# A change to a kernel

A Trainium2 kernel in raw Bass. Each change is traced through the code before it is run; then its result is given, and at the end why.

## The inputs

From the reference program:

~~~python
D_MODEL = 1024
BATCH = 1
SEQ = 512
DEPTH = 2
GRID_W = 64
CTX_LEN = 256
N_MIXERS = 2
N_FNET_LAYERS = (DEPTH + 1) // 2
N_RWKV_LAYERS = DEPTH // 2
N_VRES_LAYERS = N_RWKV_LAYERS - 1
FNET_GROUPS = 4
FNET_GROUP_DIM = D_MODEL // FNET_GROUPS
HEAD_SIZE = 64
N_HEADS = D_MODEL // HEAD_SIZE
D_DECAY_LORA = 64
D_AAA_LORA = 64
D_MV_LORA = 32
D_GATE_LORA = 128
N_DIRS = 2
N_EXPERTS = 16
D_EXPERT = 1024
CAPACITY_FACTOR = 2
NORM_EPS = 1e-6
LNX_EPS = 64e-5
HEAD_DIM = 64
N_GROUP_HEADS = 4
GROUP_WIDTH = N_GROUP_HEADS * HEAD_DIM
MIX_WIDTH = 4 * GROUP_WIDTH
MLA_Q_RANK = 256
MLA_KV_RANK = 128
MLA_NOPE = 64
MLA_ROPE = 32
MLA_V = 64
SWA_KV_HEADS = 2
SWA_WINDOW = 128
IDX_HEADS = 8
IDX_DIM = 32
DSA_TOPK = 256
FOX_HEADS = 4
D_FF = 4 * D_MODEL
ROPE_THETA = 10000.0
Q_BLOCK = 128
EPS = 1e-6
IN_WIDTH = sum(IN_SPLITS)
_drawn_inputs = setup_inputs
def setup_inputs(seed=0):
    out = dict(first_inputs(seed))
    for name, value in second_inputs(seed + 1).items():
        if name != "x":
            out[name + "_2"] = value
    return out
def setup_inputs(seed=0):
    import zlib
    import numpy as np
    out = dict(_drawn_inputs(seed))
    spreads = {}
    factors = {'ada_b': 3.033,
     'fnet_bo': 7.535,
     'rw_w1': 3.38,
     'rw_w2': 3.361,
     'rw_lnx_b': 8.0,
     'mla_q_norm_2': 8.0,
     'mla_kv_norm_2': 5.794,
     'swa_sinks_2': 8.0,
     'fox_b_f_2': 3.88}
    for name, (base, spread) in spreads.items():
        noise = np.random.default_rng([zlib.crc32(name.encode()), seed]).standard_normal(out[name].shape)
        drawn = base * np.exp(spread * noise) if base else spread * noise
        out[name] = __import__('jax').numpy.asarray(drawn.astype(out[name].dtype))
    for name, factor in factors.items():
        out[name] = (out[name] * factor).astype(out[name].dtype)
    return out
~~~

## The kernel

This version passes the check below. Parts that the changes do not touch are left out, as marked.

~~~python
import concourse.bass as bass
from concourse import mybir
from contextlib import ExitStack, contextmanager
import itertools
import math
import numpy as np
D = 1024
KT = D // 128
NX, NC = 512, 256
NE = 16
CAPX, CAPC = 2 * NX // NE, 2 * NC // NE
FILL = CAPX + CAPC
# ... lines 13 to 18 left out
CH, GC = 64, 4
NCH, NCX = (NX + NC) // CH, NX // CH
# ... lines 21 to 26 left out
_n = 0
for _name, _w in [("c", 16), ("ada_b", 96), ("norm_g", 32), ("fnet_bo", 8), ("final_g", 8), ("mix", 48),
                  ("rwp", 81), ("router", 256), ("layer2", 54), ("final2", 8)]:
# ... lines 30 to 33 left out
_n = 0
for _name, _w in [("ident", 128), ("ones", 128), ("headones", 128), ("iota_row", CAPX), ("rows", 6),
                  ("chunk", 780), ("level", 12 * CH), ("strict", 2 * CH), ("incl", 2 * CH),
                   ("eye2", CH)]:
# ... lines 38 to 41 left out
_n = 0
for _name, _w in [("cos64", 512), ("sin64", 512), ("cos32", 512), ("sin32", 512), ("rot64", 128), ("rot32", 128),
                  ("causal", 896), ("hide", 256), ("upto", 896)]:
# ... lines 45 to 48 left out
_n = 0
for _name, _w in [("C", 2 * 129), ("S", 2 * 128), ("cx", 2 * 257), ("cc", 129), ("sx", 2 * 255), ("sc", 127), ("alt", 386), ("w128", 1024)]:
    FN[_name] = (_n, _n + _w)
    _n += _w
assert _n <= 4096
# ... lines 54 to 56 left out
    "layer": dict(slab=24, filled=8, fed=0, asked=1, answered=0, nd=32, na=18, np=2),
    "ada": dict(slab=3, filled=3, fed=0, asked=0, answered=0),
}
# ... lines 60 to 98 stand in the diff
    if _k == "pre":
        RK_READ[_name] = {(4, 7)[_rest[1]]: [("act", (("pw", "pwc")[_rest[1]], _rest[0]))],
                          (5, 3)[_rest[1]]: [("act", (("pa", "pac")[_rest[1]], _rest[0]))]}
    elif _k == "z":
        RK_READ[_name] = {6: [("dve", _name)]} if _rest[1] < 11 else {}
# ... lines 104 to 110 stand in the diff
        RK_READ[_name] = {}
    elif _k == "sb":
        RK_READ[_name] = {_b: [("act", ("nt",) + _rest), ("act", ("ba",) + _rest)] for _b in (4, 5)}
    elif _k == "sk":
# ... lines 115 to 121 stand in the diff
        _by = {"mean": ("dve", ("cen",)), "gate": ("dve", ("res",)), "x0": ("lvd", ("T", _rest[0], 0, _rest[-1]) if _k == "x0" else ())}
        _by.update({_q: ("dve", _name) for _q in ("ar", "bonus")})
        RK_READ[_name] = {RK_BANK[_k][_rest[-1] if _rest else 0]: [_by.get(_k, ("act", _name))]}
RK_FREE, _last = {}, {}
for _before in (1, 0):
    for _name in RK_PE:
        RK_FREE[_name] = {_b: [(_e, _s, _was - _before) for _e, _s in _steps] for _b in RK_READ[_name] if _b in _last
                          for _was, _steps in [_last[_b]]}
        for _b, _steps in RK_READ[_name].items():
# ... lines 131 to 169 left out
for _j, _name in enumerate(AT_PE):
    _k = _name[0]
    _b = {"L": _name[-1], "T": 4 + _name[-1] % 2 if _k == "T" else 0, "A": 6, "OT": 7}.get(_k, _j % 8)
# ... lines 173 to 175 left out
    if _name in (("uq", 2), ("uq", 3)):
# ... lines 177 to 185 left out
    def next(self, *name):
        at = place_in(self.order, name)
        n, self.last = at - self.last, at
        assert n > 0, name
        return n
    def one(self, *name):
        n = self.next(*name)
        assert n == 1, name
        return n
# ... lines 195 to 201 left out
    def at(self, more=0):
# ... lines 203 to 248 left out
    def next(self, name):
        self.t[name].n += 1
        return self.t[name].at()
# ... lines 252 to 273 left out
        at = self.slot()
# ... lines 275 to 290 left out
def build(nc, slabs_d, vecs_d, tabs1_d, tabs2_d, aux_d, lora_d, x_d, ctx_d, out_d, kv_d):
# ... lines 292 to 296 left out
    with stack:
        def sb(name, shape):
            return stack.enter_context(nc.sbuf_tensor(name, shape, f32))
        def sem(name):
            return stack.enter_context(nc.semaphore(name))
# ... lines 302 to 309 left out
        work = sb("work", [128, WORK])
        PB = stack.enter_context(nc.psum_tensor("bank", [128, 8, 512], f32))
# ... lines 312 to 314 left out
        rk_pe, rk_dve, rk_act, rk_pool = (sem(n) for n in ("rk_pe", "rk_dve", "rk_act", "rk_pool"))
# ... lines 316 to 335 left out
        def cut(whole, at, *shape):
            n = math.prod(shape)
            v = whole[:, at:at + n]
            if len(shape) == 2:
                v = v.rearrange("p (a b) -> p a b", a=shape[0])
            if len(shape) == 3:
                v = v.rearrange("p (a b c) -> p a b c", a=shape[0], b=shape[1])
            return v
# ... lines 344 to 384 left out
        aff = aff_wide[:, :, 0:NE]
# ... lines 386 to 403 left out
        index_float, gate = sb("index_float", [CAPX, 2])[:, :], sb("gate", [128, 1])[:, :]
# ... lines 405 to 435 left out
        vtile, o = cut(work, o, 768), o + 768
        wa2, o = cut(work, o, 256), o + 256
        g2p, o = cut(work, o, 128), o + 128
        Y, o = cut(work, o, NX), o + NX
        Yc, o = cut(work, o, NX), o + NX
        sqs, o = cut(work, o, NX), o + NX
# ... lines 442 to 444 left out
        pp, o = cut(work, o, 10), o + 10
        lnx, o = cut(work, o, 2), o + 2
        lnxn, o = cut(work, o, 2), o + 2
# ... lines 448 to 450 left out
        bd, o = cut(work, o, 768), o + 768
        kd, o = cut(work, o, 768), o + 768
        kn, o = cut(work, o, 768), o + 768
# ... lines 454 to 459 left out
        for names in (NT, MT, MT):
            names.append(cut(work, o, NCH, CH))
# ... lines 462 to 464 left out
        XX, o = cut(work, o, 2, NCH, CH), o + 2 * 768
        NL, o = cut(work, o, NCH, CH), o + 768
# ... lines 467 to 473 stand in the diff
        hxf, hcf, rcf = flat(hx), flat(hc), flat(resc)
        E0 = ADA_SLABS + FNET_SLABS + LATE_SLABS + NE * EXPERT_SLABS + LATEST_SLABS
        ring_a, ring_b = (flat(ring[(E0 + q) % RING]) for q in (6, 5))
        BK, AM, QB, QK, BKQ = [], [], [], [], []
        for z in (hxf, ring_a):
            o = 0
            for names, *shape in ((BK, NCH, 2 * CH), (AM, NCH, 2 * CH), (QB, NCX, CH), (QK, NCX, CH)):
# ... lines 481 to 506 left out
        S, o = cut(work, o, HEADS, NX), o + HEADS * NX
# ... lines 508 to 557 left out
        OT = hx
# ... lines 559 to 602 left out
        def rk_done(engine, p, *name):
            order = {"pe": RK_PE, "dve": RK_DVE, "act": RK_ACT, "pool": RK_POOL}[engine]
            return {"pe": rk_pe, "dve": rk_dve, "act": rk_act, "pool": rk_pool}[engine], rk_count(order, p, name)
# ... lines 606 to 608 left out
        def rk_bank(*name):
            return P[list(RK_READ[name])[0]]
        def score_banks(name):
            b = {"sb": 4, "sk": 0}[name]
            return PB[:, b:b + 2, :].rearrange("p x n -> p (x n)")
        def factor_copies(name, kind):
            b, at = {"sb": 4, "sk": 0}[name], {"key": 128, "a": 384}[kind]
            return PB[:, b:b + 2, at:at + 128].rearrange("p x (c n) -> p x c n", c=2)
# ... lines 617 to 624 stand in the diff
        FIRST_PRE = (P[6], P[7]), (P[4], P[5])
        lv_dve, lv_act, lv_pool = (sem(n) for n in ("lv_dve", "lv_act", "lv_pool"))
        block = stack.enter_context(nc.Block())
        @block.sync
        def _(sp):
            sp.dma_start(vecs[:, :], vecs_d).then_inc(tables_loaded, 16)
            sp.dma_start(tabs1[:, :], tabs1_d).then_inc(tables_loaded, 16)
            sp.dma_start(resx[:, :, :], x_d.rearrange("(k p) t -> p k t", p=128)).then_inc(tables_loaded, 16)
            sp.dma_start(resc[:, :, :], ctx_d.rearrange("(k p) t -> p k t", p=128)).then_inc(tables_loaded, 16)
            def load(n, first=None):
                sp.dma_start(flat(ring[n % RING]), slabs_d[n] if first is None else slabs_d[first]).then_inc(slab_loaded[n % RING], 16)
            def load_six(n, first):
                at = n % (2 * RING)
                sp.dma_start(K.ring[at].rearrange("p a b -> p (a b)") if at >= RING else flat(ring[at]), slabs_d[first]).then_inc(slab_loaded[at], 16)
            def single(first, last, apart):
                for n in range(first, last):
                    sp.wait_ge(slab_used, n + 1 - apart)
                    load(n + RING)
            def experts(l, first, apart):
                ahead = RING if l == 0 else 2 * RING
                others = {1: ("act", "g0"), 3: ("dve", "hid0"), 5: ("act", "g1"), 7: ("dve", "hid1"), 10: ("dve", "ys0"), 11: ("dve", "ys1")}
                def pair(i, last=False):
                    by_pe = 0
                    for q in range(12):
                        if q in others:
                            engine, step = others[q]
                            if engine == "act":
                                sp.wait_ge(ex_drained_act, ex_act(l, i, step))
                            else:
                                sp.wait_ge(ex_drained, ex_dve(l, i, step))
# ... lines 655 to 675 left out
            def load_keys(p):
                sp.dma_start(ktile, kv_d[0, p]).then_inc(k_loaded, 16)
                sp.dma_start(wa2, lora_d[p, :, 0:256]).then_inc(k_loaded, 16)
            single(m0, r0 + 3, 48)
            sp.wait_ge(kv_staged, 1)
            sp.dma_start(kv_d[0, 0:KT].rearrange("q p t -> p q t"), Kst).then_inc(kv_stored, 16)
            sp.dma_start(kv_d[0, KT], Kst[:, KT - 1, :]).then_inc(kv_stored, 16)
            single(r0 + 3, r0 + 4, 48)
            sp.wait_ge(kv_stored, 32)
            load_keys(0)
            single(r0 + 4, r0 + 5, 48)
            sp.wait_ge(kv_staged, 2)
            sp.dma_start(kv_d[1, 0:KT].rearrange("q p t -> p q t"), Vst).then_inc(kv_stored, 16)
            sp.dma_start(kv_d[1, KT], Vst[:, KT - 1, :]).then_inc(kv_stored, 16)
            sp.wait_ge(kv_stored, 64)
            def load_values(p):
                sp.dma_start(vtile, kv_d[1, p]).then_inc(v_loaded, 16)
            def load_gate(p):
                sp.dma_start(g2p, lora_d[p, :, 256:384]).then_inc(g_loaded, 16)
            load_values(0)
            load_gate(0)
# ... lines 697 to 706 stand in the diff
            for loaded, n in ((k_loaded, 32), (v_loaded, 16), (g_loaded, 16)):
                sp.wait_ge(loaded, n * (KT + 1))
# ... lines 709 to 714 left out
        def _(pe):
# ... lines 716 to 820 left out
            for pair in range(2):
                for i, (src, at, n, part, _) in enumerate(FN_TILES):
# ... lines 823 to 826 left out
                    for q in range(2):
                        for k in range(2):
                            kt = 4 * pair + 2 * q + k
# ... lines 830 to 879 left out
            def moe(l, ctx):
# ... lines 881 to 951 left out
                def experts(i, by_dma=False):
# ... lines 953 to 1053 left out
                    for half in range(2):
# ... lines 1055 to 1067 left out
                        if ctx:
                            ba, bb = bank(f"sc{half}a"), bank(f"sc{half}b")
# ... lines 1070 to 1144 left out
            def turned_inverse(p, d, b, values=None):
# ... lines 1146 to 1148 left out
                for q, c in enumerate(chunks(b)):
                    m = turn2(out[:, q * CH:(q + 1) * CH], NT[d][:, c, :])
                    if values is not None:
                        mv = values_in(other, d, values, q)
# ... lines 1153 to 1177 left out
            def head_sums(p, name, x, engine, step):
                out, = banks(p, name, after=[(engine, 0) + step])
                mm(out[:, :], headones, x, 0, 1).then_inc(rk_pe, rk.next(name))
            def gate_product(p):
                pe.wait_ge(g_loaded, p * 16 + 16)
                out, = banks(p, "gate", after=[("act", 0, "var")])
                mm(out[:, :], g2p, HG, 0, 1).then_inc(rk_pe, rk.next("gate"))
# ... lines 1185 to 1189 left out
            def last_values(p, d, b):
# ... lines 1191 to 1193 left out
                m.then_inc(rk_pe, rk.one("mv", d, b))
# ... lines 1195 to 1198 left out
            def looped_levels(p, d):
# ... lines 1200 to 1202 left out
                with pe.Fori(0, LOOPED) as i:
                    for g in range(2):
# ... lines 1205 to 1208 left out
                        level_products(level_banks("HT", g), TL, NT[d], g).then_inc(rk_pe, 1)
# ... lines 1210 to 1212 left out
            def last_level(p, d, g):
                banks(p, "HT", d, LOOPED, g, after=[("lvd", 0, "T", d, LOOPED, g), ("lva", 0, "HT", d, LOOPED, g)])
                level_products(level_banks("last", g), TL, NT[d], g).then_inc(rk_pe, rk.one("HT", d, LOOPED, g))
            def chain(p, d, j):
                c = CHAIN[d][j]
                out = banks(p, "z", d, j, after=[("dve", d, "zi", d) if j == 1 else ("dve", 0, "z", d, j - 1)]
                             + [("dve", d, "yf", 1 - d)] * (j == GC))
                if c >= GC:
                    m = heads2(P[7][:, CH * (c - GC):CH * (c - GC + 1)], Z[d], Rt[d][:, c - GC, :])
# ... lines 1222 to 1228 stand in the diff
                for q, c in enumerate(chunks(b)):
                    odd, at = c % 2, 256 * q - 64 * (c % 2)
                    if b:
                        factors = arx[d][:, c // 2 - GC // 2, 2 * odd:2 * odd + 3, :]
                        a = arx[d][:, c // 2 - GC // 2, 3 * odd, :]
                    else:
                        factors, a = arc[d][:, c // 2, odd:odd + 2, :], arc[d][:, c // 2, 2 * odd, :]
                    def places(out):
                        if b:
                            return out[:, at:at + 192].rearrange("p (m n) -> p m n", m=3)
                        if odd:
                            return out[:, at:at + 128].rearrange("p (m n) -> p m n", m=2)
                        return out[:, at:at + 256].rearrange("p (m n) -> p m n", m=2)[:, :, 0:CH]
                    heads2(places(outb), bd[:, c * CH:(c + 1) * CH], factors)
# ... lines 1243 to 1248 stand in the diff
                out, = banks(p, "wu", d, b, after=[("lvd", 0, "T", d, LEVELS, int(b > 0)), ("act", 0, "mv", d, b)])
                for q, c in enumerate(chunks(b)):
                    m = heads2(out[:, q * 128:(q + 1) * 128], XT[:, c, :], AM[d][:, c, :])
                m.then_inc(rk_pe, rk.one("wu", d, b))
# ... lines 1253 to 1257 left out
            def chunk_products(p, d, b, beside=None):
# ... lines 1259 to 1269 left out
                m.then_inc(rk_pe, rk.one("ar", d, b))
                if beside is not None:
                    mo.then_inc(rk_pe, rk.one("kv", d, beside))
            def chunk_sums(p, d, b, beside=None):
                outs = [P[n] for n in RK_READ["kv", d, b]]
                pe.wait_ge(*rk_done("pe", p, "kv", d, b))
# ... lines 1276 to 1319 left out
            pe.wait_ge(*rk_done("act", -1, *RK_ACT[-1]))
            pe.wait_ge(*rk_done("dve", -1, *RK_DVE[-1]))
            for p in range(KT):
                for d in range(2):
                    a = 1 - d
                    steps = iter(range(1, NCH))
# ... lines 1326 to 1367 stand in the diff
                    chunk_products(p, d, 2)
                    chunk_sums(p, d, 2)
                assert rk.rest() == 0
            pe.wait_ge(*rk_done("dve", KT - 1, *RK_DVE[-1]))
            pe.wait_ge(*rk_done("act", KT - 1, *RK_ACT[-1]))
            for j in range(1, NCH):
                chain(KT, 1, j)
# ... lines 1375 to 1381 left out
            pe.wait_ge(*rk_done("dve", KT, "res"))
# ... lines 1383 to 1412 left out
            with me.loop("layer", 2) as l:
# ... lines 1414 to 1472 left out
                def times_values(u, h):
# ... lines 1474 to 1477 left out
                    vt, vc = values(v, h)
# ... lines 1479 to 1655 left out
        def _(act):
# ... lines 1657 to 1795 left out
                act.activation(kn, ktile, ACT.Square, scale=pp[:, 4:5]).then_inc(rk_act, rk.next("kq"))
            def sigmoids(p, d):
                act.wait_ge(*(rk_done("dve", p, "pp") if d == 0 else rk_done("pool", p - 1, "dec", 0, 2)))
                for h, (names, lo, hi) in enumerate(((("pw", "pa"), GC, NCH), (("pwc", "pac"), 0, GC))):
                    n = (hi - lo) * CH
                    act.wait_ge(*rk_done("pe", p, "pre", d, h))
                    bw, ba = (P[b] for b in RK_READ["pre", d, h]) if p >= 0 else FIRST_PRE[h]
                    act.activation(lw65[:, lo:hi, 1:65], bw[:, 0:n].rearrange(CHUNKED, c=hi - lo), ACT.Sigmoid, bias=pp[:, d:d + 1]).then_inc(rk_act, rk.next(names[0], d))
                    act.activation(bd[:, lo * CH:hi * CH], ba[:, 0:n], ACT.Sigmoid, bias=pp[:, 2 + d:3 + d]).then_inc(rk_act, rk.next(names[1], d))
            def key_factors(p, d):
                act.wait_ge(*rk_done("act", p, "pac", d))
                act.activation(kd, bd, ACT.Identity, bias=pp[:, 9:10], scale=pp[:, 5:6]).then_inc(rk_act, rk.next("ka", d))
# ... lines 1808 to 1814 left out
            def key_roots(p):
                act.wait_ge(*rk_done("act", p, "kn", 1))
                act.activation(kn, kn, ACT.Exp, scale=-0.5).then_inc(rk_act, rk.next("kr"))
            def variance_logs(p):
                logs(p, sqs, rk_bank("var")[:, :], eps[:, 1:2], 1.0 / CH, "var")
            def variance_roots(p):
                act.wait_ge(*rk_done("act", p, "var"))
                act.activation(sqs, sqs, ACT.Exp, scale=-0.5).then_inc(rk_act, rk.next("rs"))
# ... lines 1823 to 1825 left out
            def affine(p):
                act.wait_ge(*rk_done("dve", p, "yn"))
                act.activation(Yc, Yc, ACT.Identity, bias=lnx[:, 1:2], scale=lnx[:, 0:1]).then_inc(rk_act, rk.next("aff"))
            def scanned(d):
                return (Lx65[:, :, 1:65], Lx65[:, :, 0:64]) if d == 0 else (Rev65[:, :, 0:64], Rev65[:, :, 1:65])
            def inverse_decays(p, d):
                act.wait_ge(*rk_done("dve", p, "scan", d))
                act.activation(E3.rearrange(CHUNKED, c=NCH), scanned(d)[0], ACT.Exp, scale=-DECAY).then_inc(rk_act, rk.next("e3", d))
            def earlier_decays(p, d):
                act.wait_ge(*rk_done("dve", p, "scan", d))
                act.activation(lw65[:, :, 1:65], scanned(d)[1], ACT.Exp, scale=DECAY).then_inc(rk_act, rk.next("elw", d))
            def own_decays(p, d):
                act.wait_ge(*rk_done("dve", p, "scan", d))
                act.activation(Ex.rearrange(CHUNKED, c=NCX), scanned(d)[0][:, GC:NCH, :], ACT.Exp, scale=DECAY)
                act.activation(ETa[d].unsqueeze(2), Lx65[:, :, 64:65], ACT.Exp, scale=DECAY).then_inc(rk_act, rk.next("exps", d))
            def score_copy(p, d, b):
                p3 = score_banks("sb").rearrange(CHUNKED, c=GC)
                if b:
                    act.wait_ge(*rk_done("pe", p, "sb", d, b))
                    act.activation(QB[d][:, GC * b - GC:GC * b, :], p3[:, :, CH:128], ACT.Copy, scale=-1.0)
                copied(p, NT[d][:, GC * b:GC * b + GC, :], p3[:, :, 0:CH], "nt", d, b, scale=-1.0)
            def factors_turned(p, d, b):
                cs_ = slice(GC * b, GC * b + GC)
                act.wait_ge(*rk_done("pe", p, "sb", d, b))
                act.activation(BK[d][:, cs_, 0:CH].rearrange(PAIRED, i=2), factor_copies("sb", "key"), ACT.Copy, scale=-1.0)
                copied(p, AM[d][:, cs_, 0:CH].rearrange(PAIRED, i=2), factor_copies("sb", "a"), "ba", d, b)
            def inverse_copy(p, d, b):
                copied(p, WU[:, GC * b:GC * b + GC, :], ONE(rk_bank("wu", d, b)[:, :]), "wu", d, b, scale=0.5)
            def level_copies(p, d, l):
                for g in range(2):
                    act.wait_ge(*rk_done("pe", p, "L", d, l - 1, g))
                    act.activation(by_halves(NT[d], g), level_banks("HT", g), ACT.Copy).then_inc(lv_act, 1)
# ... lines 1858 to 1872 stand in the diff
                    dst = Rx[:, 1 + f, :] if what == "r" else {"k": Kst, "v": Vst}[what][:, f, at:at + n]
                    taken += 1
# ... lines 1875 to 1884 left out
            for p in range(KT):
                for d in range(2):
# ... lines 1887 to 1919 stand in the diff
                    inverse_copy(p, d, 2)
                    score_copy(p, a, 2)
# ... lines 1922 to 2075 left out
        def _(v):
# ... lines 2077 to 2089 left out
            def bc(x, *shape):
# ... lines 2091 to 2383 left out
                v.tensor_scalar(column(9), column(5), -1.0, 1.0, ALU.mult, ALU.add).then_inc(rk_dve, rk.next("pp"))
            def totals(p, d):
                v.wait_ge(*rk_done("act", p - 1 if d == 0 else p, "exps", d))
                v.tensor_copy(ETd[d], ETa[d]).then_inc(rk_dve, rk.one("et", d))
            def first_step(p, d, b):
                v.wait_ge(*rk_done("pe", p, "x0", d, b))
                v.tensor_tensor(TL[:, GC * b:GC * b + GC, :], rk_bank("x0", d, b)[:, 0:256].rearrange(CHUNKED, c=GC),
                                bc(levels[:, 1 - d, 0, :].unsqueeze(1), 128, GC, CH), ALU.mult).then_inc(lv_dve, 1)
# ... lines 2392 to 2399 left out
            def chain(p, d, j):
                v.wait_ge(*rk_done("pe", p, "z", d, j))
                if j < NCH - 1:
                    c = CHAIN[d][j]
                    v.scalar_tensor_tensor(Z[d], rk_bank("z", d, j)[:, 0:CH], ETd[d][:, c:c + 1], Bc[d][:, c, :], ALU.mult, ALU.add).then_inc(rk_dve, rk.next("z", d, j))
                else:
                    v.tensor_tensor(Y, Y, P[7][:, :], ALU.add).then_inc(rk_dve, rk.next("yf", d))
            def scan(p, d):
# ... lines 2408 to 2415 left out
                v.scalar_tensor_tensor(kn, ktile, column(4), kn, ALU.mult, ALU.mult).then_inc(rk_dve, rk.next("kkn"))
            def decayed_sums(p, d):
                v.wait_ge(*rk_done("act", p, "elw", d))
                v.wait_ge(*rk_done("dve", p if d == 0 else p - 1, "kkn"))
                out, keys = arx[d][:, :, 0:4:3, :], kn[:, NC:768].rearrange("p (q i n) -> p q i n", i=2, n=CH)
                v.tensor_tensor(out, keys, lw65[:, GC:NCH, 1:65].rearrange(PAIRED, i=2), ALU.mult)
            def decayed_context(p, d):
                out, keys = arc[d][:, :, 0:3:2, :], kn[:, 0:NC].rearrange("p (q i n) -> p q i n", i=2, n=CH)
                v.tensor_tensor(out, keys, lw65[:, 0:GC, 1:65].rearrange(PAIRED, i=2), ALU.mult).then_inc(rk_dve, rk.next("ara", d))
# ... lines 2425 to 2428 left out
            def weighted_keys(p):
                v.wait_ge(*rk_done("pool", p, "ksm", 1))
                v.scalar_tensor_tensor(ksr, ksum, column(6), r_of(p + 1), ALU.mult, ALU.mult).then_inc(rk_dve, rk.one("ksr"))
            def masked_scores(p, d, b):
                cs_, xb = slice(GC * b, GC * b + GC), slice(GC * b - GC, GC * b)
                incl_d = bc(tab("incl")[:, d * CH:(d + 1) * CH].unsqueeze(1), 128, GC, CH)
                v.wait_ge(*rk_done("pe", p, "sk", d, b))
# ... lines 2436 to 2438 left out
                v.tensor_tensor(MT[d][:, cs_, :], p3[:, :, 0:CH], bc(tab("strict")[:, d * CH:(d + 1) * CH].unsqueeze(1), 128, GC, CH), ALU.mult).then_inc(rk_dve, rk.next("mt", d, b))
            def turned_keys(p, d, b):
                cs_ = slice(GC * b, GC * b + GC)
                v.wait_ge(*rk_done("pe", p, "sk", d, b))
                v.tensor_copy(BK[d][:, cs_, CH:128].rearrange(PAIRED, i=2), factor_copies("sk", "key")).then_inc(rk_dve, rk.next("kt", d, b))
            def centred(p):
                v.wait_ge(*rk_done("pe", p, "mean"))
                v.scalar_tensor_tensor(Yc, rk_bank("mean")[:, :], -1.0 / CH, Y, ALU.mult, ALU.add).then_inc(rk_dve, rk.next("cen"))
            def normed(p):
                v.wait_ge(*rk_done("act", p, "rs"))
# ... lines 2449 to 2462 stand in the diff
                p3 = rk_bank("ar", d, b)[:, :].rearrange(CHUNKED, c=GC)
                if b:
                    v.tensor_tensor(Rt[d][:, xb, :].rearrange(PAIRED, i=2), p3[:, :, CH:128].rearrange(PAIRED, i=2),
                                    arx[d][:, 2 * b - 2:2 * b, 1:5:3, :], ALU.add)
                v.tensor_tensor(At[d][:, cs_, :], p3[:, :, 0:CH], bc(eye2.unsqueeze(1), 128, GC, CH), ALU.add).then_inc(rk_dve, rk.one("ar", d, b))
            def additions(p, d, b):
                cs_ = slice(GC * b, GC * b + GC)
                v.wait_ge(*rk_done("pe", p, "bc", d, b))
                p3 = rk_bank("kv", d, b)[:, 0:256].rearrange(CHUNKED, c=GC)
                v.tensor_tensor(Bc[d][:, cs_, :], p3, bc(ETd[d][:, cs_].unsqueeze(2), 128, GC, CH), ALU.mult).then_inc(rk_dve, rk.one("bc", d, b))
                if b:
                    v.wait_ge(*rk_done("pe", p, "y", d, b))
                    p2 = P[list(RK_READ["kv", d, b])[1]][:, 0:256]
                    y = Y[:, 256 * (b - 1):256 * b]
                    if d == 0:
                        v.tensor_copy(y, p2).then_inc(rk_dve, rk.one("y", d, b))
                    else:
                        v.tensor_tensor(y, y, p2, ALU.add).then_inc(rk_dve, rk.one("y", d, b))
            def first_state(p, d):
                v.wait_ge(*rk_done("dve", p, "bc", d, 2))
                v.tensor_copy(Z[d], Bc[d][:, CHAIN[d][0], :]).then_inc(rk_dve, rk.one("zi", d))
            for turn, (what, half) in enumerate(WIDE):
                for k in range(KT):
# ... lines 2486 to 2504 left out
                    if (what, half, k) == ("r", 1, 3):
                        identities()
                        decayed_sums(-1, 0)
                        decayed_context(-1, 0)
# ... lines 2509 to 2515 stand in the diff
                masked_scores(-1, 0, b)
                turned_keys(-1, 0, b)
            v.drain().then_inc(rk_dve, rk.rest())
            for p in range(KT):
                for d in range(2):
# ... lines 2521 to 2524 left out
                    steps = iter(range(1, NCH))
                    first_step(p, d, 0)
                    chain(p, a, next(steps))
# ... lines 2528 to 2578 stand in the diff
                chain(KT, 1, j)
            centred(KT)
            normed(KT)
            with_bonus(KT)
            gated(KT)
            v.wait_ge(*rk_done("pool", KT - 1, "dec", 0, 2))
# ... lines 2585 to 2597 left out
            def pair_added(sq, squared, k):
                v.wait_ge(squared, k + 2)
                v.tensor_tensor(sq[:, k, :], sq[:, k, :], sq[:, k + 1, :], ALU.add).then_inc(final_added, 1)
# ... lines 2601 to 2808 left out
        def _(pool):
# ... lines 2810 to 2875 left out
            rk = Steps(RK_POOL)
            def masked_scores(p, d, b):
                xb = slice(GC * b - GC, GC * b)
                pool.wait_ge(*rk_done("act", p, "nt", d, b))
                pool.tensor_tensor(QB[d][:, xb, :], QB[d][:, xb, :], tab("incl")[:, d * CH:(d + 1) * CH].unsqueeze(1).to_broadcast([128, GC, CH]),
                                   ALU.mult).then_inc(rk_pool, rk.next("qm", d, b))
# ... lines 2882 to 2894 stand in the diff
                    pool.wait_ge(*rk_done("act", p, "e3", d))
# ... lines 2896 to 2901 stand in the diff
                                       Ex[:, 256 * b - 256:256 * b].rearrange(halves, i=2, n=CH), ALU.mult)
                pool.tensor_tensor(bd[:, cs_], bd[:, cs_], E3[:, cs_], ALU.mult)
                pool.tensor_tensor(kd[:, cs_], kd[:, cs_], E3[:, cs_], ALU.mult).then_inc(rk_pool, rk.next("dec", d, b))
            def unit_scores(p, d, b):
                cs_ = slice(GC * b, GC * b + GC)
                pool.wait_ge(*rk_done("act", p, "nt", d, b))
                pool.tensor_tensor(NT[d][:, cs_, :], NT[d][:, cs_, :], tab("strict")[:, d * CH:(d + 1) * CH].unsqueeze(1).to_broadcast([128, GC, CH]), ALU.mult)
                pool.drain()
# ... lines 2910 to 2917 stand in the diff
                for d in range(2):
                    before = p - 1 if d == 0 else p
# ... lines 2920 to 3031 left out
        for j, at in enumerate(range(0, a.shape[0], 128)):
# ... lines 3033 to 3038 left out
    for name, T, at in (("x", 512, 0), ("c", 256, 257)):
# ... lines 3040 to 3046 left out
def lay_out(i):
# ... lines 3048 to 3107 left out
    kv = np.concatenate([np.arange(128 * h, 128 * h + 64) for h in range(4)] + [np.arange(128 * h + 64, 128 * h + 128) for h in range(4)])
# ... lines 3109 to 3143 left out
def kernel(**inputs):
# ... lines 3145 to 3152 left out
    kv = nc.dram_tensor("kv", (2, KT + 1, 128, 768), _mybir.dt.float32, kind="Internal").ap()
# ... lines 3154 to 3156 left out
~~~

## The check

Each version is built for the chip and then run in the instruction-level simulator with its race detector on. The run must end, and the outputs must be finite and agree with the reference within bounds. A version can fail by a data race, a semaphore race, a deadlock, NaN or inf, wrong values, a read of memory that it has not written, or a refusal by the build. The simulator fills memory that was never written with NaN and refuses most reads of bytes that still belong to an earlier tile.

## Change 1, to the kernel above

~~~diff
--- before.py
+++ after.py
@@ -60,39 +60,36 @@
 RK_PE, RK_DVE, RK_ACT, RK_POOL = [], [], [], []
 LV_DVE, LV_ACT, LV_POOL = [], [], []
 LEVELS, LOOPED = 6, 5
-EARLY = (4, 5)
 for _d in range(2):
     _a = 1 - _d
     _zs = iter([("z", _a, _j) for _j in range(1, NCH)])
     _z = lambda n=1: [next(_zs) for _ in range(n)]
     RK_PE += [("vt", 0), ("vt", 1)] if _d == 0 else []
-    RK_PE += [("x0", _d, 0), ("pre", _a, 0), ("pre", _a, 1)] + _z() + [("x0", _d, 1), ("mv", _d, 0)] + _z()
-    RK_PE += [("x0", _d, 2), ("mv", _d, 1)] + _z() + [("mv", _d, 2)] + _z()
-    RK_PE += [("kn", 0)] + _z() + [("kn", 1), ("var",)] if _d else []
+    RK_PE += [("x0", _d, 0)] + _z() + [("pre", _a, 0), ("pre", _a, 1), ("x0", _d, 1), ("mv", _d, 0)] + _z()
+    RK_PE += [("x0", _d, 2), ("mv", _d, 1), ("mv", _d, 2)] + [("bonus",), ("kn", 0), ("kn", 1)] * _d
     RK_PE += [("L", _d, _l, _g) for _l in range(LOOPED) for _g in range(2)]
-    RK_PE += [("HT", _d, LOOPED, 0)] + _z() + [("HT", _d, LOOPED, 1)] + _z() + [("gate",), ("bonus",)] * _d
-    RK_PE += [("sb", _a, 0), ("sk", _a, 0)] + _z() + [("wu", _d, 0)] + _z() + [("wu", _d, 1)] + _z()
-    RK_PE += [("sb", _a, 1), ("sk", _a, 1)] + _z() + [("wu", _d, 2)] + [_n for _n in _zs]
-    RK_PE += [("ar", _d, 0), ("kv", _d, 0), ("sb", _a, 2), ("sk", _a, 2)] + [("mean",)] * _a + [("bc", _d, 0), ("ar", _d, 1), ("kv", _d, 1)]
+    RK_PE += [("HT", _d, LOOPED, 0)] + _z() + [("HT", _d, LOOPED, 1)] + _z() + [("var",)] * _d
+    RK_PE += _z() + [("sb", _a, 0), ("sk", _a, 0)] + _z() + [("wu", _d, 0)] + _z() + [("wu", _d, 1)] + _z()
+    RK_PE += _z() + [("sb", _a, 1), ("sk", _a, 1)] + _z() + [("wu", _d, 2)] + _z()
+    RK_PE += [("ar", _d, 0), ("kv", _d, 0), ("sb", _a, 2), ("sk", _a, 2)] + [("gate",) if _d else ("mean",)] + [("bc", _d, 0), ("ar", _d, 1), ("kv", _d, 1)]
     RK_PE += [("bc", _d, 1), ("y", _d, 1), ("kv", _d, 2), ("ar", _d, 2), ("bc", _d, 2), ("y", _d, 2)]
     _zs = iter([("z", _a, _j) for _j in range(1, NCH - 1)])
-    RK_DVE += [("pp",)] * _d + [("et", _d)] + _z(EARLY[_d]) + [("scan", _a)]
-    RK_DVE += [("kkn",), ("yn",), ("ara", _a)] if _d else [("ksr",)]
-    RK_DVE += _z(2) + ([("res1",), ("lnx",), ("res",), ("bonus",)] if _d else [("ara", _a)]) + [("mt", _a, 0)] + _z() + [("kt", _a, 0)] + _z(2)
-    RK_DVE += [_n for _n in _zs] + [("mt", _a, 1), ("kt", _a, 1), ("yf", _a), ("ar", _d, 0), ("mt", _a, 2), ("kt", _a, 2)] + [("cen",)] * _a
-    RK_DVE += [("bc", _d, 0), ("ar", _d, 1), ("bc", _d, 1), ("y", _d, 1), ("ar", _d, 2), ("bc", _d, 2), ("y", _d, 2), ("zi", _d)]
-    RK_ACT += [("kq",)] if _d else [("vt", 0), ("vt", 1)]
-    RK_ACT += [("pw", _a), ("pa", _a), ("pwc", _a), ("pac", _a), ("mv", _d, 0), ("mv", _d, 1), ("ka", _a), ("mv", _d, 2)]
-    RK_ACT += [("kn", 0), ("kn", 1), ("var",), ("kr",)] * _d + [("e3", _a), ("elw", _a), ("exps", _a)] + [("rs",), ("aff",)] * _d
-    RK_ACT += [("nt", _a, 0), ("ba", _a, 0), ("wu", _d, 0), ("wu", _d, 1), ("nt", _a, 1), ("ba", _a, 1), ("wu", _d, 2)]
+    RK_DVE += [("pp",)] * _d + [("et", _d)] + _z(2) + [("scan", _a)] + [("bonus",), ("kkn",)] * _d + [("ara", _a)]
+    RK_DVE += _z(2) + [("ksr",)] * _a + _z() + [("mt", _a, 0)] + _z() + [("kt", _a, 0)] + _z() + [("yn",)] * _d + _z(2)
+    RK_DVE += [("mt", _a, 1)] + _z() + [("kt", _a, 1), ("yf", _a), ("ar", _d, 0), ("mt", _a, 2), ("kt", _a, 2)] + ([("res1",), ("lnx",)] if _d else [("cen",)])
+    RK_DVE += [("bc", _d, 0), ("ar", _d, 1), ("bc", _d, 1), ("y", _d, 1)] + [("res",)] * _d + [("ar", _d, 2), ("bc", _d, 2), ("y", _d, 2), ("zi", _d)]
+    RK_ACT += [] if _d else [("vt", 0), ("vt", 1)]
+    RK_ACT += [("pw", _a), ("pa", _a), ("pwc", _a), ("pac", _a)] + [("kq",)] * _d + [("mv", _d, _b) for _b in range(3)]
+    RK_ACT += [("kn", 0), ("kn", 1)] * _d + [("ka", _a)] + [("kr",)] * _d + [("elw", _a), ("e3", _a), ("exps", _a)] + [("var",), ("rs",)] * _d
+    RK_ACT += [("nt", _a, 0), ("ba", _a, 0), ("wu", _d, 0)] + [("aff",)] * _d + [("wu", _d, 1), ("nt", _a, 1), ("ba", _a, 1), ("wu", _d, 2)]
     RK_ACT += [("nt", _a, 2), ("ba", _a, 2)] + [("sq",)] * _a
-    RK_POOL += [("qm", _d, 1), ("qm", _d, 2), ("kdk", _a), ("ksm", _a), ("bdk", _a)] + [("dec", _a, _b) for _b in range(3)]
+    RK_POOL += [("qm", _d, 1), ("qm", _d, 2), ("kdk", _a), ("bdk", _a), ("dec", _a, 0), ("ksm", _a), ("dec", _a, 1), ("dec", _a, 2)]
     LV_DVE += [("T", _d, 0, _b) for _b in range(3)] + [("T", _d, _l, _g) for _l in range(1, LEVELS + 1) for _g in range(2)]
     LV_ACT += [("HT", _d, _l, _g) for _l in range(1, LEVELS) for _g in range(2)]
     LV_POOL += [("ni", _d, _b) for _b in range(3)]
 LV_FIRST = 2
-RK_BANK = {"vt": (0, 1), "x0": (2, 0, 2), "mv": (1, 0, 1), "kn": (3, 4), "var": (5,), "gate": (5,), "bonus": (4,),
-           "mean": (3,), "wu": (2, 3, 2), "ar": (6, 6, 5)}
+RK_BANK = {"vt": (0, 1), "x0": (2, 0, 2), "mv": (1, 0, 1), "kn": (3, 4), "var": (3,), "gate": (7,), "bonus": (5,),
+           "mean": (7,), "wu": (2, 3, 2), "ar": (6, 6, 5)}
 RK_READ = {}
 for _name in RK_PE:
     _k, _rest = _name[0], _name[1:]
@@ -104,7 +101,7 @@
         if _rest[1] == GC:
             RK_READ[_name][7] = [("dve", ("yf", _rest[0]))]
     elif _k == "kv":
-        RK_READ[_name] = {(7, 3, 7)[_rest[1]]: [("dve", ("bc",) + _rest)]}
+        RK_READ[_name] = {(3, 0, 3)[_rest[1]]: [("dve", ("bc",) + _rest)]}
         if _rest[1]:
             RK_READ[_name][(None, 2, 4)[_rest[1]]] = [("dve", ("y",) + _rest)]
     elif _k in ("bc", "y"):
@@ -115,7 +112,7 @@
         RK_READ[_name] = {_b: [("dve", ("kt",) + _rest)] for _b in (0, 1)}
     elif _k == "L":
         _d, _l, _g = _rest
-        RK_READ[_name] = {4 * _g + _b: [("lvd", ("T", _d, _l + 1, _g))] if _b < 2 else [("lva", ("HT", _d, _l + 1, _g))] for _b in range(4 - _g)}
+        RK_READ[_name] = {4 * _g + _b: [("lvd", ("T", _d, _l + 1, _g))] if _b < 2 else [("lva", ("HT", _d, _l + 1, _g))] for _b in range(4)}
     elif _k == "HT":
         RK_READ[_name] = {(2, 0)[_rest[2]] + _b: [("lvd", ("T", _rest[0], LEVELS, _rest[2]))] for _b in range(2)}
     else:
@@ -467,7 +464,7 @@
         WU, o = cut(work, o, NCH, 2 * CH), o + 2 * 768
         Vt, o = cut(work, o, NCH, CH), o + 768
         ksr, o = cut(work, o, NX), o + NX
-        bonus, o = cut(work, o, NX), o + NX
+        bonus, o = cut(work, o, 2, NX), o + 2 * NX
         assert o <= rw0 + 2 * KT * 768 + 3 * 768, o
         XT, TL = XX[:, 0, :, :], NL
         lw65, Lx65, Rev65 = (z.rearrange("p (c n) -> p c n", c=NCH) for z in (lw, Lx, Rev))
@@ -617,8 +614,7 @@
         PAIRED = "p (q i) n -> p q i n"
         def level_banks(kind, g):
             b = {"H": (0, 4), "HT": (2, 6), "last": (2, 0)}[kind][g]
-            at = 3 * CH * (b == 6)
-            return PB[:, b:b + 2, at:at + 3 * CH].rearrange("p x (i n) -> p x i n", i=3)
+            return PB[:, b:b + 2, 0:3 * CH].rearrange("p x (i n) -> p x i n", i=3)
         def by_halves(z, g):
             return z[:, 6 * g:6 * g + 6, :].rearrange("p (i x) n -> p x i n", x=2)
         FIRST_KEYS = P[5], P[4]
@@ -697,10 +693,10 @@
             with sp.Fori(0, KT) as p:
                 sp.wait_ge(*rk_done("dve", p, "ksr"))
                 load_keys(p + 1)
+                sp.wait_ge(*rk_done("dve", p, "bonus"))
+                load_values(p + 1)
                 sp.wait_ge(*rk_done("dve", p, "res"))
                 load_gate(p)
-                sp.wait_ge(*rk_done("dve", p, "bonus"))
-                load_values(p + 1)
             sp.wait_ge(slab_used, r0 + 7 - 48)
             load(r0 + 5 + RING)
             load(r0 + 6 + RING)
@@ -1222,7 +1218,7 @@
                 if j < NCH - 1:
                     m = heads2(out[0][:, 0:CH], At[d][:, c, :], Z[d])
                 m.then_inc(rk_pe, rk.next("z", d, j))
-            def scores(p, d, b):
+            def scores(p, d, b, between=None):
                 banks(p, "sb", d, b, after=[("pool", 0, "dec", d, b), ("dve", 0, "ara", d)])
                 banks(p, "sk", d, b)
                 outb, outk = score_banks("sb"), score_banks("sk")
@@ -1243,6 +1239,8 @@
                     turned = 512 * (q // 2) + 384 + 64 * odd
                     mb = turn2(outb[:, turned:turned + CH], a)
                     mk = heads2(places(outk), kd[:, c * CH:(c + 1) * CH], factors, across=True)
+                    if q == 1 and between is not None:
+                        chain(p, d, between)
                 mb.then_inc(rk_pe, rk.next("sb", d, b))
                 mk.then_inc(rk_pe, rk.one("sk", d, b))
             def inverse_times(p, d, b):
@@ -1326,42 +1324,39 @@
                     if d == 0:
                         turned_values(p)
                     turned_inverse(p, d, 0)
+                    chain(p, a, next(steps))
                     lora_products(p, a)
-                    chain(p, a, next(steps))
                     turned_inverse(p, d, 1, 0)
                     chain(p, a, next(steps))
                     turned_inverse(p, d, 2, 1)
-                    chain(p, a, next(steps))
                     last_values(p, d, 2)
-                    chain(p, a, next(steps))
                     if d == 1:
+                        head_sums(p, "bonus", ksr, "dve", ("ksr",))
                         key_sums(p, 0)
-                        chain(p, a, next(steps))
                         key_sums(p, 1)
-                        head_sums(p, "var", sqs, "act", ("sq",))
                     looped_levels(p, d)
                     last_level(p, d, 0)
                     chain(p, a, next(steps))
                     last_level(p, d, 1)
                     chain(p, a, next(steps))
                     if d == 1:
-                        gate_product(p)
-                        head_sums(p, "bonus", ksr, "dve", ("ksr",))
-                    scores(p, a, 0)
+                        head_sums(p, "var", sqs, "act", ("sq",))
+                    scores(p, a, 0, between=next(steps))
                     chain(p, a, next(steps))
                     inverse_times(p, d, 0)
                     chain(p, a, next(steps))
                     inverse_times(p, d, 1)
                     chain(p, a, next(steps))
-                    scores(p, a, 1)
+                    scores(p, a, 1, between=next(steps))
                     chain(p, a, next(steps))
                     inverse_times(p, d, 2)
-                    for j in steps:
-                        chain(p, a, j)
+                    chain(p, a, next(steps))
                     chunk_products(p, d, 0, beside=0)
                     scores(p, a, 2)
                     if d == 0:
                         head_sums(p, "mean", Y, "dve", ("yf", 1))
+                    else:
+                        gate_product(p)
                     chunk_sums(p, d, 0)
                     chunk_products(p, d, 1, beside=1)
                     chunk_sums(p, d, 1, beside=2)
@@ -1858,15 +1853,15 @@
             act.drain().then_inc(lv_act, LV_FIRST)
             for what, half in WIDE:
                 if (what, half) == ("r", 0):
+                    sigmoids(-1, 0)
                     squared_keys(-1)
-                    sigmoids(-1, 0)
-                    key_factors(-1, 0)
                     act.preload_act_table_set("natural_log_exp_and_others")
                     key_logs(-1)
+                    key_factors(-1, 0)
                     key_roots(-1)
                 if (what, half) == ("r", 1):
+                    earlier_decays(-1, 0)
                     inverse_decays(-1, 0)
-                    earlier_decays(-1, 0)
                     own_decays(-1, 0)
                 for b, m4, at, n in wide(what, half):
                     f = 4 * half + m4
@@ -1887,33 +1882,34 @@
                     a = 1 - d
                     if d == 0:
                         turned_values(p)
-                    else:
+                    sigmoids(p, a)
+                    if d == 1:
                         squared_keys(p)
-                    sigmoids(p, a)
                     for b in range(3):
-                        if b == 2:
-                            key_factors(p, a)
                         copied(p, AM[d][:, GC * b:GC * b + GC, CH:128], ONE(rk_bank("mv", d, b)[:, 0:256]), "mv", d, b)
                     act.preload_act_table_set("natural_log_exp_and_others")
                     if d == 1:
                         key_logs(p)
-                        variance_logs(p)
-                        key_roots(p)
                     for l in range(1, LEVELS):
                         level_copies(p, d, l)
-                        if l == 2 - d:
+                        if l == 1:
+                            key_factors(p, a)
+                        elif l == 2 and d == 1:
+                            key_roots(p)
+                        elif l == 2 + d:
+                            earlier_decays(p, a)
+                        elif l == 3 + d:
                             inverse_decays(p, a)
-                        elif l == 3 - d:
-                            earlier_decays(p, a)
-                        elif l == 4 - d:
+                        elif l == 4 + d:
                             own_decays(p, a)
-                        elif l == 4:
-                            variance_roots(p)
-                        elif l == 5 and d == 1:
-                            affine(p)
+                    if d == 1:
+                        variance_logs(p)
+                        variance_roots(p)
                     score_copy(p, a, 0)
                     factors_turned(p, a, 0)
                     inverse_copy(p, d, 0)
+                    if d == 1:
+                        affine(p)
                     inverse_copy(p, d, 1)
                     score_copy(p, a, 1)
                     factors_turned(p, a, 1)
@@ -2449,14 +2445,14 @@
                 v.tensor_tensor(Yc, Yc, sqs, ALU.mult).then_inc(rk_dve, rk.next("yn"))
             def with_bonus(p):
                 v.wait_ge(*rk_done("act", p, "aff"))
-                v.tensor_tensor(Yc, Yc, bonus, ALU.add).then_inc(rk_dve, rk.next("res1"))
+                v.tensor_tensor(Yc, Yc, bonus[:, (p - 1) % 2, :], ALU.add).then_inc(rk_dve, rk.next("res1"))
             def gated(p):
                 v.wait_ge(*rk_done("pe", p, "gate"))
                 v.wait_ge(*rk_done("dve", p, "res1"))
                 v.tensor_tensor(r_of(p), Yc, rk_bank("gate")[:, :], ALU.mult).then_inc(rk_dve, rk.next("res"))
             def bonuses(p):
                 v.wait_ge(*rk_done("pe", p, "bonus"))
-                v.tensor_tensor(bonus, rk_bank("bonus")[:, :], vtile[:, NC:768], ALU.mult).then_inc(rk_dve, rk.one("bonus"))
+                v.tensor_tensor(bonus[:, p % 2, :], rk_bank("bonus")[:, :], vtile[:, NC:768], ALU.mult).then_inc(rk_dve, rk.one("bonus"))
             def transitions(p, d, b):
                 cs_, xb = slice(GC * b, GC * b + GC), slice(GC * b - GC, GC * b)
                 v.wait_ge(*rk_done("pe", p, "ar", d, b))
@@ -2509,7 +2505,7 @@
                 results += len(wide(what, half))
             v.wait_ge(mix_filled, results)
             v.drain()
-            for z in (Y, Yc, bonus):
+            for z in (Y, Yc, bonus[:, 0, :], bonus[:, 1, :]):
                 v.memset(z, 0.0)
             v.wait_ge(v_loaded, 16)
             for b in range(3):
@@ -2528,51 +2524,51 @@
                     first_step(p, d, 1)
                     chain(p, a, next(steps))
                     first_step(p, d, 2)
-                    for _ in range(EARLY[d] - 2):
-                        chain(p, a, next(steps))
                     scan(p, a)
+                    if d == 1:
+                        bonuses(p)
                     for l in range(1, LEVELS):
                         step_of(p, d, l, 0)
                         step_of(p, d, l, 1)
-                        if l == 1 and d == 1:
+                        if l == 2 and d == 1:
                             normed_keys(p)
-                        elif l == 4 and d == 1:
-                            normed(p)
+                        elif l == 3 + d:
                             decayed_sums(p, a)
-                        elif l == 4:
-                            weighted_keys(p)
-                        elif l == 5 and d == 1:
+                        elif l == 4 + d:
                             decayed_context(p, a)
-                        elif l == 5:
-                            decayed_sums(p, a)
                     for g in range(2):
                         inverse(p, d, g)
                         chain(p, a, next(steps))
-                    if d == 1:
-                        with_bonus(p)
-                        v.tensor_copy(lnx, lnxn).then_inc(rk_dve, rk.one("lnx"))
-                        gated(p)
-                        bonuses(p)
-                    else:
-                        decayed_context(p, a)
+                    if d == 0:
+                        weighted_keys(p)
+                    chain(p, a, next(steps))
                     masked_scores(p, a, 0)
                     chain(p, a, next(steps))
                     turned_keys(p, a, 0)
-                    for j in steps:
-                        if j < NCH - 1:
-                            chain(p, a, j)
+                    chain(p, a, next(steps))
+                    if d == 1:
+                        normed(p)
+                    chain(p, a, next(steps))
+                    chain(p, a, next(steps))
                     masked_scores(p, a, 1)
+                    chain(p, a, next(steps))
                     turned_keys(p, a, 1)
-                    chain(p, a, NCH - 1)
+                    chain(p, a, next(steps))
                     transitions(p, d, 0)
                     masked_scores(p, a, 2)
                     turned_keys(p, a, 2)
                     if d == 0:
                         centred(p)
+                    else:
+                        with_bonus(p)
+                        v.tensor_copy(lnx, lnxn).then_inc(rk_dve, rk.one("lnx"))
                     additions(p, d, 0)
-                    for b in (1, 2):
-                        transitions(p, d, b)
-                        additions(p, d, b)
+                    transitions(p, d, 1)
+                    additions(p, d, 1)
+                    if d == 1:
+                        gated(p)
+                    transitions(p, d, 2)
+                    additions(p, d, 2)
                     first_state(p, d)
                 assert rk.rest() == 0
             for j in range(1, NCH):
@@ -2882,13 +2878,14 @@
             def raw_keys(p, d):
                 pool.wait_ge(*rk_done("act", p, "ka", d))
                 pool.tensor_tensor(kd, kd, ktile, ALU.mult).then_inc(rk_pool, rk.next("kdk", d))
+                pool.wait_ge(*rk_done("dve", p if d == 0 else p - 1, "kkn"))
+                pool.tensor_tensor(bd, bd, kn, ALU.mult).then_inc(rk_pool, rk.one("bdk", d))
+            def key_sum(p, d):
                 pool.wait_ge(*rk_done("pool", p, "kdk", d))
                 if d == 0:
                     pool.tensor_copy(ksum, kd[:, NC:768]).then_inc(rk_pool, rk.one("ksm", d))
                 else:
                     pool.tensor_tensor(ksum, ksum, kd[:, NC:768], ALU.add).then_inc(rk_pool, rk.one("ksm", d))
-                pool.wait_ge(*rk_done("dve", p if d == 0 else p - 1, "kkn"))
-                pool.tensor_tensor(bd, bd, kn, ALU.mult).then_inc(rk_pool, rk.one("bdk", d))
             def decayed(p, d, b):
                 cs_ = slice(256 * b, 256 * b + 256)
                 if b == 0:
@@ -2896,6 +2893,7 @@
                     pool.wait_ge(*rk_done("pool", p, "bdk", d))
                 else:
                     pool.wait_ge(*rk_done("act", p, "exps", d))
+                    pool.wait_ge(*rk_done("pool", p, "ksm", d))
                     r = Rx[:, p + 2 if d == 0 else p + 1, 256 * b - 256:256 * b]
                     halves = "p (q i n) -> p q i n"
                     pool.tensor_tensor(arx[d][:, 2 * b - 2:2 * b, 1:5:3, :], r.rearrange(halves, i=2, n=CH),
@@ -2910,8 +2908,10 @@
                 pool.tensor_tensor(NT[d][:, cs_, :], NT[d][:, cs_, :], eye2.unsqueeze(1).to_broadcast([128, GC, CH]), ALU.add).then_inc(lv_pool, 1)
             def directions(p, a):
                 raw_keys(p, a)
-                for b in range(3):
-                    decayed(p, a, b)
+                decayed(p, a, 0)
+                key_sum(p, a)
+                decayed(p, a, 1)
+                decayed(p, a, 2)
             directions(-1, 0)
             assert rk.rest() == 0
             for p in range(KT):
~~~

### Trace

Step 1. The hunks in order.
- Lists: `EARLY` goes. `RK_PE/DVE/ACT/POOL` are reordered: `pre` after the first z, `bonus` and `kn` before the levels, `var` after HT, `gate` late, `yn`/`aff`/`res1`/`res` late, `ksm` after `dec 0`.
- `RK_BANK`: var 3, gate 7, bonus 5, mean 7. kv takes (3,0,3). L with g=1 takes banks 4 to 7.
- `bonus` becomes 2×NX.
- `level_banks` loses the offset in bank 6.
- SP: values load before gate load.
- PE: `scores` gains `between`; the pass is reordered.
- ACT: prelude and pass are reordered.
- DVE: bonus is indexed by parity, both halves are cleared, the pass is reordered.
- Pool: `key_sum` is split out and `dec` for b>0 waits on `ksm`.

Step 2. PE list against PE emission. NCH=12, so z runs 1..11. The list gives x0 0, z1, pre, x0 1, mv 0, z2, x0 2, mv 1, mv 2, (bonus, kn 0, kn 1), L, HT 0, z3, HT 1, z4, (var), z5, sb 0, sk 0, z6, wu 0, z7, wu 1, z8, z9, sb 1, sk 1, z10, wu 2, z11. Emission makes the same calls. Inside `scores(p, a, 0, between=next(steps))` the chain runs at q==1, before `mb.then_inc(rk_pe, rk.next("sb", d, b))`, so z5 increments before sb, as listed. The inner `chain(p, d, between)` sees d=a, which is the wanted direction. The tail `ar 0, kv 0, sb 2, sk 2, gate or mean, bc 0` also agrees. Every `one` has its direct predecessor.

Step 3. DVE list. Emission: et, z1, z2, scan, (bonus, kkn), ara, z3, z4, (ksr), z5, mt 0, z6, kt 0, z7, (yn), z8, z9, mt 1, z10, kt 1, yf, ar 0, mt 2, kt 2, res1 and lnx or cen, bc 0, ar 1, bc 1, y 1, (res), ar 2. The list has ten z entries split 2+2+1+1+1+2+1, which matches. `rk.one("ksr")` follows z4, `rk.one("bonus")` follows scan, and `rk.one("ar", d, 2)` follows res or y 1.

Step 4. ACT and Pool lists. In ACT d=1: pw, pa, pwc, pac, kq, mv 0..2, kn 0, kn 1, ka (l=1), kr (l=2), elw (3), e3 (4), exps (5), var, rs, nt 0, ba 0, wu 0, aff, wu 1. For d=0, elw, e3 and exps fall at 2, 3, 4. Both match. The prelude runs sigmoids, kq, kn, ka, kr, elw, e3, exps, also in list order. Pool: kdk, bdk, dec 0, ksm, dec 1, dec 2; each `one` follows its predecessor.

Step 5. Does the late key path race on kd or ksum? `dec 0` writes kd[0:256]; `ksm` reads `kd[:, NC:768]`, columns 256..767. `dec 1` writes 256..511 only after `pool.wait_ge(*rk_done("pool", p, "ksm", d))`. `ksm` waits on kdk. The next `ksm` with d=0 overwrites ksum, which DVE's `ksr` read: Pool's kdk waits on ka, ka is behind kq on ACT, and ktile for p+1 is sent only after SP waits `ksr`. The wait inside `squared_keys` is left out; a square of the new keys has to have it.

Step 6. Does `load_keys(p+1)` overwrite live data? ksr waits for `ksm 1`, which follows kdk 1 and ka 1, hence pac 1 and both `pre` products. So ktile and wa2 are finished with.

Step 7. Is a reader left on a bank? `RK_FREE` is rebuilt from the new lists.
- Bank 7: pre (pwc), L g=1 (HT copies), z4..z11 (yf), then mean (cen) or gate (res), then pre. Only z1 and z2 precede L, so no sum for Y is open in bank 7 while L runs; z4 comes after HT 1.
- The waits of `looped_levels` are left out. PE still wrote mv 2 into bank 1 after ACT's mv 0, and mv 0 follows pwc on ACT, so bank 7 is free at the first L.
- Bank 6: z2, L, z3; z3 waits for the lva copy of `L(d,4,1)`.
- Bank 3: pre 1, kn 0, L, HT 0, var, wu 1, kv 0, kv 2. kv 0 stays open until bc 0; between lie sb 2 (4,5), sk 2 (0,1) and mean or gate (7). None touches 3.
- Bank 0: sk 2, then kv 1 after kt 2, closed by bc 1.

The has_written rule (the Trainium skill's PSUM page) clears a whole bank per quadrant, so open groups that each start need separate banks or separate quadrants; they have them. The chain inside `scores` writes banks 6 and 7, while scores write 4, 5, 0, 1.

Step 8. Are the level views consistent? HT with g=1 now covers banks 6 and 7, columns 0..191; PE writes and ACT reads through the same `level_banks`. `_b < 2` gives 4,5 to DVE and 6,7 to ACT. That fits (0,4) and (2,6).

Step 9. Deadlock in pass d=1? `aff` sits between wu 0 and wu 1 on ACT. It waits for yn, which follows z7 on DVE; PE issues z7 before wu 1. z7 needs z6 on DVE, which needs mt 0, which needs sk 0: all earlier on PE. yn needs rs, which ACT issues before nt 0, from var, issued before scores. z9 inside scores 1 needs DVE z8 only, and DVE's mt 1 comes after z9. Bank 5 must be freed by DVE's bonus before L; DVE runs `bonuses` before its level steps, and its PE sum needs ksr from pass d=0. No cycle. At l=2 `normed_keys` needs kr, which ACT issues after its l=2 copies, and those need only L of level 1.

Step 10. SP order: `bonus` precedes `res` on DVE, so SP's waits are monotone. vtile is replaced after the bonus has been formed; the earlier vt turns precede it on PE. `gate_product` waits `p * 16 + 16`: one initial load plus p loop loads. g2p is overwritten only after res.

Step 11. The two bonus halves. At p=0 `(p - 1) % 2` is 1, cleared by the new memsets. `bonuses(p)` writes p%2 and `with_bonus(p)` reads the other. At KT=8 the read is half 1, written at p=7. Is the write visible? The VectorE page says DRAIN is no fence, but `with_bonus` waits on aff, and L waited on DVE's bonus through bank 5, long before. The 2 KiB of growth is bounded by an assert whose `rw0` is left out; the sum cannot be formed.

Step 12. lw65, bd and kd rewrites: elw now precedes e3, both after scan, and both read Lx or Rev. Sigmoids of the next pass wait on PE's pre, issued after scores 2, which read bd and kd and itself waited for ara. Closed.

Step 13. Prelude and tail. kq after sigmoids means key sums into P5 and P4 come after the sigmoid reads of those banks. In the tail, mean into 7 waits yf; var waits sq, behind cen; gate into 7 waits var, hence cen. The wait rule of `banks` at p=KT is left out; the older chain already met L on bank 6 there, so z3 raises no new kind of wait. Whether var's wait on bank 3 (a level step now, formerly pa) is skipped at KT rests in unseen lines, though pa at KT could not have arrived either.

Step 14. No fault stands in the printed lines. The riskiest access is the chain's bank 7 between L and mean/gate, closed by z4 coming after HT 1 and by the `yf` entry in `RK_READ`. A residual doubt is the tail's bank waits and the work assert. The forecast is a pass.

Verdict before the run: it passes the check (chance of passing: 80 in 100).

### Result

The version passed the check. It also gave the right result on a Trainium2 chip.

## Why change 1 passed

A near version failed with a data race:

~~~text
RaceCondition: Single-core race (core 0)
WRITE(work) without proper synchronization with prior op READ(work) which is Pool instruction #76, but this WRITE is only synchronized with Pool instructions through #73.
Prior Instruction I-23255 :  PL TensorCopy wait:S[rk_pool]>=11 out=[dt.float32@work_set+11032:[[25344, 128], [1, 512]]] in=[dt.float32@work_set+7680:[[25344, 128], [1, 512]]]  update:S[rk_pool]++1
Current Instruction I-23259 :  PL TensorTensor out=[dt.float32@work_set+7680:[[25344, 128], [1, 256]]] in=[dt.float32@work_set+7680:[[25344, 128], [1, 256]], dt.float32@ring2_set+3584:[[4096, 128], [1, 256]]] op=AluOpType.mult  update:S[rk_pool]++1
~~~

From that version to this one:

~~~diff
--- before.py
+++ after.py
@@ -2894,4 +2894,5 @@
                 else:
                     pool.wait_ge(*rk_done("act", p, "exps", d))
+                    pool.wait_ge(*rk_done("pool", p, "ksm", d))
                     r = Rx[:, p + 2 if d == 0 else p + 1, 256 * b - 256:256 * b]
                     halves = "p (q i n) -> p q i n"
~~~

The easiest place to break is the key sum, now moved behind `decayed(p, a, 0)`. `key_sum` reads `kd[:, NC:768]`, columns 256 to 767. `decayed` with b=1 then rewrites columns 256 to 511 and with b=2 columns 512 to 767.

In the old order `ksm` came before `bdk`, so `pool.wait_ge(*rk_done("pool", p, "bdk", d))` in `dec 0` covered the sum as well. In the new list the order is `kdk`, `bdk`, `dec 0`, `ksm`; for direction 0 these are entries 11, 12, 13 and 14. The `bdk` wait no longer reaches the sum, and `exps` counts ACT steps. The added `pool.wait_ge(*rk_done("pool", p, "ksm", d))` closes the gap.

The near version lacks only that line. Its message names I-23255, a `TensorCopy` that reads 512 columns from `work_set+7680` after `rk_pool` reaches 11, the `kdk` count. I-23259 writes 256 columns at the same offset, synchronised only through Pool instruction #73, while the read is #76.

The deciding rule is the message's: Pool issue order alone does not order this write after that read. The GPSIMD page limits its stated hazard to partitions written by a different core. The near version on a chip: not run.

The trace in hindsight. The forecast was right. Step 5 decided it: it set `ksm`'s columns 256..767 against the write of `dec 1` at 256..511 and closed the overlap with the added `ksm` wait, the very line the near version lacks.

Step 14 ranked bank 7 as the riskiest access, while the near run points to `kd`.

Steps 5, 7, 11 and 13 rested partly on left-out lines: the wait in `squared_keys`, the waits of `looped_levels`, `rw0`, and `banks` at p=KT. The pass settles that the work assert holds and that the tail ends with right values, on the chip as well as in the simulator.

To carry over. To be kept in mind: when a Pool read moves behind a step whose wait used to cover it, recount which semaphore value the later in-place write waits for, and require one that includes the moved read, or an explicit drain between the two, even on the same engine.
